# Expert stage: the low-half split of the early U tiles moves from the Vector engine to GpSimd

A Trainium2 kernel in raw Bass, reviewed for correctness before it was run.

## The reference

~~~python
import jax
import jax.numpy as jnp
from jax import lax
import numpy as np
D_MODEL = 1024
BATCH = 1
SEQ = 512
DEPTH = 1
HEAD_DIM = 64
RWKV_WIDTH = D_MODEL // 2
RWKV_HEADS = RWKV_WIDTH // HEAD_DIM
ATTN_WIDTH = D_MODEL - RWKV_WIDTH
ATTN_HEADS = ATTN_WIDTH // HEAD_DIM
MIX_WIDTH = RWKV_WIDTH + ATTN_WIDTH
DECAY_RANK = 64
ICLR_RANK = 64
GATE_RANK = 128
RWKV_SPLITS = (RWKV_WIDTH, 2 * RWKV_WIDTH, 3 * RWKV_WIDTH, 3 * RWKV_WIDTH + DECAY_RANK, 3 * RWKV_WIDTH + DECAY_RANK + ICLR_RANK)
RWKV_COLS = 3 * RWKV_WIDTH + DECAY_RANK + ICLR_RANK + GATE_RANK
IN_COLS = RWKV_COLS + 3 * ATTN_WIDTH
DILATED_PATTERNS = ((128, 1), (512, 4), (2048, 16))
ROPE_THETA = 10000.0
PEER_HEADS = 8
PEER_N_KEYS = 128
PEER_N_EXPERTS = PEER_N_KEYS * PEER_N_KEYS
PEER_QUERY_DIM = 256
PEER_SUBKEY_DIM = PEER_QUERY_DIM // 2
PEER_TOPK = 16
PEER_TOKEN_BLOCK = 128
RMS_EPS = 1e-6
GN_EPS = 64e-5
kernel_name = 'hybrid_rwkv7_dilated_attn_peer'
def rms_norm(x, g):
    xf = x.astype(jnp.float32)
    y = xf * lax.rsqrt(jnp.mean(xf * xf, axis=-1, keepdims=True) + RMS_EPS)
    return (y * g.astype(jnp.float32)).astype(x.dtype)
def rope(x):
    s, dh = x.shape[1], x.shape[-1]
    inv_freq = ROPE_THETA ** (-jnp.arange(0, dh, 2, dtype=jnp.float32) / dh)
    ang = jnp.arange(s, dtype=jnp.float32)[:, None] * inv_freq[None, :]
    cos = jnp.cos(ang)[None, :, None, :]
    sin = jnp.sin(ang)[None, :, None, :]
    xf = x.astype(jnp.float32)
    x1, x2 = xf[..., : dh // 2], xf[..., dh // 2:]
    return jnp.concatenate([x1 * cos - x2 * sin, x1 * sin + x2 * cos], axis=-1).astype(x.dtype)
def rwkv7_time_mix(z, mu, w0, w_up, a0, a_up, g_up, k_k, k_a, r_k, gn_w, gn_b):
    f32 = jnp.float32
    b, s, _ = z.shape
    zf = z.astype(f32)
    z_prev = jnp.pad(zf, ((0, 0), (1, 0), (0, 0)))[:, :-1]
    zm = zf + (z_prev - zf) * mu.astype(f32)
    r, k, v, wd, ad, gd = jnp.split(zm, RWKV_SPLITS, axis=-1)
    w_log = -jax.nn.softplus(-(w0.astype(f32) + jnp.tanh(wd) @ w_up.astype(f32))) - 0.5
    decay = jnp.exp(-jnp.exp(w_log))
    a = jax.nn.sigmoid(a0.astype(f32) + ad @ a_up.astype(f32))
    g = jax.nn.sigmoid(gd) @ g_up.astype(f32)
    def heads(t):
        return t.reshape(b, s, RWKV_HEADS, HEAD_DIM)
    kk = heads(k * k_k.astype(f32))
    kk = kk / jnp.maximum(jnp.sqrt(jnp.sum(kk * kk, axis=-1, keepdims=True)), 1e-12)
    k = k * (1.0 + (a - 1.0) * k_a.astype(f32))
    r_h, k_h, v_h, w_h, a_h = heads(r), heads(k), heads(v), heads(decay), heads(a)
    def step(state, inp):
        r_t, w_t, k_t, v_t, a_t, b_t = inp
        sa = jnp.einsum('bhij,bhj->bhi', state, a_t)
        state = (state * w_t[:, :, None, :] + sa[..., None] * b_t[:, :, None, :]
                 + v_t[..., None] * k_t[:, :, None, :])
        return state, jnp.einsum('bhij,bhj->bhi', state, r_t)
    xs = tuple(jnp.moveaxis(t, 1, 0) for t in (r_h, w_h, k_h, v_h, -kk, kk * a_h))
    state0 = jnp.zeros((b, RWKV_HEADS, HEAD_DIM, HEAD_DIM), f32)
    _, y = lax.scan(step, state0, xs)
    y = jnp.moveaxis(y, 0, 1)
    mean = jnp.mean(y, axis=-1, keepdims=True)
    var = jnp.mean(jnp.square(y - mean), axis=-1, keepdims=True)
    y = ((y - mean) * lax.rsqrt(var + GN_EPS)).reshape(b, s, RWKV_WIDTH) * gn_w.astype(f32) + gn_b.astype(f32)
    bonus = jnp.sum(r_h * k_h * r_k.astype(f32), axis=-1, keepdims=True) * v_h
    return ((y + bonus.reshape(b, s, RWKV_WIDTH)) * g).astype(z.dtype)
def dilated_window_partial(q, k, v, window, dilation):
    f32 = jnp.float32
    b, s, h, dh = q.shape
    n = window // dilation
    span = dilation * n
    sp = -(-s // span) * span
    nb = sp // span
    def to_blocks(t):
        t = jnp.pad(t.astype(f32), ((0, 0), (0, sp - s), (0, 0), (0, 0)))
        t = jnp.moveaxis(t.reshape(b, sp // dilation, dilation, h, dh), 2, 1)
        return t.reshape(b, dilation, nb, n, h, dh)
    def with_prev(t):
        prev = jnp.pad(t, ((0, 0), (0, 0), (1, 0), (0, 0), (0, 0), (0, 0)))[:, :, :-1]
        return jnp.concatenate([prev, t], axis=3)
    qb = to_blocks(q)
    kw = with_prev(to_blocks(k))
    vw = with_prev(to_blocks(v))
    scores = jnp.einsum('brnqhd,brnkhd->brnhqk', qb, kw) * (dh ** -0.5)
    qi = jnp.arange(n)[:, None]
    ki = jnp.arange(2 * n)[None, :]
    dist = n + qi - ki
    band = (dist >= 0) & (dist <= n)
    valid = band[None] & ((jnp.arange(nb)[:, None, None] > 0) | (ki[None] >= n))
    scores = jnp.where(valid[None, None, :, None], scores, -jnp.inf)
    m = jnp.max(scores, axis=-1)
    p = jnp.exp(scores - m[..., None])
    l = jnp.sum(p, axis=-1)
    num = jnp.einsum('brnhqk,brnkhd->brnqhd', p, vw)
    def from_blocks(t):
        rest = t.shape[4:]
        t = jnp.moveaxis(t.reshape(b, dilation, sp // dilation, *rest), 1, 2)
        return t.reshape(b, sp, *rest)[:, :s]
    return from_blocks(num), from_blocks(jnp.moveaxis(m, 3, 4)), from_blocks(jnp.moveaxis(l, 3, 4))
def dilated_mixture_attention(z):
    b, s, _ = z.shape
    q, k, v = jnp.split(z, 3, axis=-1)
    q = rope(q.reshape(b, s, ATTN_HEADS, HEAD_DIM))
    k = rope(k.reshape(b, s, ATTN_HEADS, HEAD_DIM))
    v = v.reshape(b, s, ATTN_HEADS, HEAD_DIM)
    parts = [dilated_window_partial(q, k, v, w, d) for (w, d) in DILATED_PATTERNS]
    m_all = jnp.stack([p[1] for p in parts])
    wts = jnp.exp(m_all - jnp.max(m_all, axis=0))
    num = sum(p[0] * wts[i][..., None] for i, p in enumerate(parts))
    den = sum(p[2] * wts[i] for i, p in enumerate(parts))
    return (num / den[..., None]).reshape(b, s, ATTN_WIDTH).astype(z.dtype)
def peer_ffn(x, w_q, sub_keys, u_tab, v_tab):
    f32 = jnp.float32
    b, s, d = x.shape
    q = jnp.einsum('bsd,dq->bsq', x, w_q).reshape(b, s, PEER_HEADS, 2, PEER_SUBKEY_DIM)
    scores = jnp.einsum('bshcq,ckq->bshck', q.astype(f32), sub_keys.astype(f32))
    top_s, top_i = lax.top_k(scores, PEER_TOPK)
    cand_s = (top_s[..., 0, :, None] + top_s[..., 1, None, :]).reshape(b, s, PEER_HEADS, PEER_TOPK * PEER_TOPK)
    cand_i = (top_i[..., 0, :, None] * PEER_N_KEYS + top_i[..., 1, None, :]).reshape(b, s, PEER_HEADS, PEER_TOPK * PEER_TOPK)
    best_s, pos = lax.top_k(cand_s, PEER_TOPK)
    expert = jnp.take_along_axis(cand_i, pos, axis=-1)
    gate = jax.nn.softmax(best_s, axis=-1).astype(x.dtype)
    t = b * s
    nblk = t // PEER_TOKEN_BLOCK
    xb = x.reshape(nblk, PEER_TOKEN_BLOCK, d)
    eb = expert.reshape(nblk, PEER_TOKEN_BLOCK, PEER_HEADS, PEER_TOPK)
    gb = gate.reshape(nblk, PEER_TOKEN_BLOCK, PEER_HEADS, PEER_TOPK)
    def eval_block(args):
        xc, ec, gc = args
        u = u_tab[ec]
        act = jax.nn.gelu(jnp.einsum('cd,chkd->chk', xc, u), approximate=False)
        return jnp.einsum('chk,chkd->cd', act * gc, v_tab[ec])
    y = lax.map(eval_block, (xb, eb, gb))
    return y.reshape(b, s, d)
def setup_inputs(seed: int = 0) -> dict:
    key = jax.random.key(seed)
    ks = jax.random.split(key, 22)
    L, D = DEPTH, D_MODEL
    f32 = jnp.float32
    def nrm(k, shape, scale):
        return jax.random.normal(k, shape, f32) * scale
    return {
        'x': nrm(ks[0], (BATCH, SEQ, D), 1.0),
        'norm_mix': 1.0 + nrm(ks[1], (L, D), 0.02),
        'w_in': nrm(ks[2], (L, D, IN_COLS), D ** -0.5),
        'rwkv_mu': jax.random.uniform(ks[3], (L, RWKV_COLS), f32),
        'rwkv_w0': jax.random.uniform(ks[4], (L, RWKV_WIDTH), f32, -6.0, -1.0),
        'rwkv_w_up': nrm(ks[5], (L, DECAY_RANK, RWKV_WIDTH), 0.1),
        'rwkv_a0': nrm(ks[6], (L, RWKV_WIDTH), 0.1),
        'rwkv_a_up': nrm(ks[7], (L, ICLR_RANK, RWKV_WIDTH), 0.5 * ICLR_RANK ** -0.5),
        'rwkv_g_up': nrm(ks[8], (L, GATE_RANK, RWKV_WIDTH), GATE_RANK ** -0.5),
        'rwkv_k_k': 0.85 + nrm(ks[9], (L, RWKV_WIDTH), 0.02),
        'rwkv_k_a': 1.0 + nrm(ks[10], (L, RWKV_WIDTH), 0.02),
        'rwkv_r_k': nrm(ks[11], (L, RWKV_HEADS, HEAD_DIM), 0.1),
        'rwkv_gn_w': 1.0 + nrm(ks[12], (L, RWKV_WIDTH), 0.02),
        'rwkv_gn_b': nrm(ks[13], (L, RWKV_WIDTH), 0.02),
        'w_out': nrm(ks[14], (L, MIX_WIDTH, D), MIX_WIDTH ** -0.5),
        'norm_ffn': 1.0 + nrm(ks[15], (L, D), 0.02),
        'peer_w_q': nrm(ks[16], (L, D, PEER_HEADS * PEER_QUERY_DIM), D ** -0.5),
        'peer_sub_keys': nrm(ks[17], (L, 2, PEER_N_KEYS, PEER_SUBKEY_DIM), PEER_SUBKEY_DIM ** -0.5),
        'peer_u': nrm(ks[18], (L, PEER_N_EXPERTS, D), D ** -0.5),
        'peer_v': nrm(ks[19], (L, PEER_N_EXPERTS, D), 0.5),
        'norm_final': 1.0 + nrm(ks[20], (D,), 0.02),
    }
def reference(x, norm_mix, w_in, rwkv_mu, rwkv_w0, rwkv_w_up, rwkv_a0, rwkv_a_up, rwkv_g_up,
              rwkv_k_k, rwkv_k_a, rwkv_r_k, rwkv_gn_w, rwkv_gn_b, w_out, norm_ffn,
              peer_w_q, peer_sub_keys, peer_u, peer_v, norm_final):
    h = x
    for layer in range(DEPTH):
        xn = rms_norm(h, norm_mix[layer])
        z = jnp.einsum('bsd,dc->bsc', xn, w_in[layer])
        y_rwkv = rwkv7_time_mix(z[..., :RWKV_COLS], rwkv_mu[layer], rwkv_w0[layer], rwkv_w_up[layer],
                                rwkv_a0[layer], rwkv_a_up[layer], rwkv_g_up[layer], rwkv_k_k[layer],
                                rwkv_k_a[layer], rwkv_r_k[layer], rwkv_gn_w[layer], rwkv_gn_b[layer])
        y_attn = dilated_mixture_attention(z[..., RWKV_COLS:])
        mixed = jnp.concatenate([y_rwkv, y_attn], axis=-1)
        h = h + jnp.einsum('bsm,md->bsd', mixed, w_out[layer])
        h = h + peer_ffn(rms_norm(h, norm_ffn[layer]), peer_w_q[layer], peer_sub_keys[layer],
                         peer_u[layer], peer_v[layer])
    return rms_norm(h, norm_final)
_drawn_inputs = setup_inputs
def setup_inputs(seed=0):
    import zlib
    import numpy as np
    out = dict(_drawn_inputs(seed))
    spreads = {}
    factors = {}
    for name, (base, spread) in spreads.items():
        noise = np.random.default_rng([zlib.crc32(name.encode()), seed]).standard_normal(out[name].shape)
        drawn = base * np.exp(spread * noise) if base else spread * noise
        out[name] = jnp.asarray(drawn.astype(out[name].dtype))
    for name, factor in factors.items():
        out[name] = (out[name] * factor).astype(out[name].dtype)
    return out
~~~

## The kernel before

This version passed the check below.

Parts that the change does not touch are left out, as marked.

~~~python
from contextlib import ExitStack
import concourse.bass as bass
import concourse.mybir as mybir
import numpy as np
F32 = mybir.dt.float32
F32R = mybir.dt.float32r
U32 = mybir.dt.uint32
ALU = mybir.AluOpType
ACT = mybir.ActivationFunctionType
AX = mybir.AxisListType.X
P = 128
D = 1024
T = 512
KT = D // P
TT = T // P
HD = 64
HP = 4
C = 64
NCH = T // C
NRW = 14
NQK = 8
NV = 4
NWIN = NRW + NQK + NV
PH = 8
TOPK = 16
NKEY = 128
NCAND = 64
RAW = 6
RQ = 4
SPL = 3
KAPPA = float(np.exp(-0.5))
RMS_EPS = 1e-6
GN_EPS = 64e-5
LOWEST = -3.0e38
GT = TT - 1
TD = GT * P
SW = 64
NSW = TD // SW
NSEL = PH * TOPK
NEARLY = 24
NMID = 28
NAHEAD = NEARLY + NMID
NLATE = NKEY - NAHEAD
# ... lines 44 to 48 left out
ROUTE_TILES = route_tiles()
CONST_COLS = {}
LATE_CONSTS = ("ident", "iota", "row_starts")
def build_constants():
# ... lines 53 to 64 left out
    put("iota", np.tile(np.arange(P), (P, 1)))
    starts = [0, 16, 24, 32, 40, 44, 48, 52] + list(range(56, 64))
    put("row_starts", np.tile(starts, (P, 1)))
# ... lines 68 to 89 left out
    put("keep", np.tile((np.arange(T) % C != 0), (P, 1)))
# ... lines 91 to 99 left out
NCONST = max(b for _, b in CONST_COLS.values())
NKEEP = CONST_COLS["late"][1]
PARAM_COLS = {}
# ... lines 103 to 107 left out
NPARAM = _at
# ... lines 109 to 120 left out
def next_stage(nc, S):
    for s in S.cleared:
        nc.release_semaphore(s)
# ... lines 124 to 142 left out
def project(nc, S, dram):
    sem = S.sem
    with ExitStack() as ctx:
        def sb(name, shape, dt=F32):
            return ctx.enter_context(nc.sbuf_tensor(name, shape, dt))
# ... lines 148 to 184 left out
        @block.gpsimd
        def _(pool):
            st = Steps(pool, S.own_pool, S.counts)
            st.do(pool.memset(zb[:, :, 0:1], 0.0), s_zero)
            st.do(pool.memset(S.q_padded[:, :, :], 0.0), s_zero)
        @block.scalar
        def _(act):
# ... lines 192 to 215 left out
        def _(dve):
# ... lines 217 to 224 left out
            def take(n):
# ... lines 226 to 235 left out
                st.settle()
                st.do(v.tensor_tensor(zd[:, n % 2, :], z_prev, z, ALU.subtract))
                st.settle()
                st.do(v.scalar_tensor_tensor(S.zm[:, n, :], zd[:, n % 2, :], S.param("mu", n), z, ALU.mult, ALU.add))
# ... lines 240 to 253 left out
            for n in range(NWIN):
                dve.wait_ge(s_hi, n + 1)
                st.do(v.tensor_tensor(w_lo[:, n % SPL, :], raw[:, n % RAW, :], w_hi[:, n % SPL, :].bitcast(F32),
                                      ALU.subtract), s_lo)
                if n == 0:
                    for k in range(KT):
                        dve.wait_ge(s_xhi, k + 1)
                        st.do(v.scalar_tensor_tensor(xn_lo[:, k, :], xt[:, k, :], S.param("g_mix", k),
                                                     xn_hi[:, k, :].bitcast(F32), ALU.mult, ALU.subtract), s_xlo)
                if n == SPL - 1:
                    inverse_rms()
# ... lines 265 to 317 left out
def attend(nc, S, dram):
    sem = S.sem
    with ExitStack() as ctx:
        def sb(name, shape, dt=F32):
            return ctx.enter_context(nc.sbuf_tensor(name, shape, dt))
# ... lines 323 to 331 left out
        NU = 8 * TT
# ... lines 333 to 424 left out
def prepare(nc, S, dram):
    sem = S.sem
    with ExitStack() as ctx:
        def sb(name, shape, dt=F32):
            return ctx.enter_context(nc.sbuf_tensor(name, shape, dt))
# ... lines 430 to 438 left out
        R, K, V, WA, G = S.zm[:, 0:4, :], S.zm[:, 4:8, :], S.zm[:, 8:12, :], S.zm[:, 12, :], S.zm[:, 13, :]
# ... lines 440 to 498 left out
        @block.gpsimd
        def _(pool):
            st = Steps(pool, S.own_pool, S.counts)
            st.do(pool.tensor_scalar(omka[:, :], S.param_all("k_a"), -1.0, 1.0, ALU.mult, ALU.add), s_pd)
            pool.wait_ge(s_k, 1)
            st.do(pool.tensor_tensor(tmp[:, :, :], R, K, ALU.mult), s_rk)
        @block.vector
        def _(dve):
# ... lines 507 to 530 left out
            st.settle()
            st.do(v.tensor_tensor(prev[:, :, :], cum[:, :, :], sw[:, :, :], ALU.subtract), s_prev)
            for j in range(HP):
                dve.wait_ge(s_invb, j + 1)
# ... lines 535 to 557 left out
def norm_step(S, dve, v, st, step, half):
# ... lines 559 to 566 left out
    elif step == 1:
        st.do(v.tensor_tensor(y, y, bc(mean, 2, HD), ALU.subtract))
    elif step == 2:
        st.do(v.tensor_tensor(sq, y, y, ALU.mult))
# ... lines 571 to 579 left out
def scan(nc, S, dram):
    sem = S.sem
    with ExitStack() as ctx:
        def sb(name, shape, dt=F32):
            return ctx.enter_context(nc.sbuf_tensor(name, shape, dt))
        HC = NCH // 2
# ... lines 586 to 611 left out
        NL = 5
# ... lines 613 to 618 left out
        @block.gpsimd
        def _(pool):
            st = Steps(pool, S.own_pool, S.counts)
            for buf in (bbd, kbd, lbd, rbtbd, aktbd, rktbd, abd, rbd):
                st.do(pool.memset(buf[:, :, :, :], 0.0), s_zero)
            st.do(pool.memset(st_s[:, 0, :, :], 0.0), s_zero)
            for ch in range(NCH):
                pool.wait_ge(s_tt0, 2 * (ch + 1))
                st.do(pool.tensor_tensor(ttbd[:, ch % HC], ttbd[:, ch % HC], bc(S.const("ident"), 1, HP), ALU.add),
                      s_eye)
            bonus = S.zm[:, 0:HP, :]
            st.do(pool.tensor_tensor(bonus, bonus, bc(S.param_all("gn_b"), 2, T), ALU.add))
        @block.tensor
        def _(pe):
# ... lines 633 to 852 left out
def normalise_heads(nc, S, dram):
    sem = S.sem
    s_tr = sem("n_tr")
    with nc.Block() as block:
        M = S.mixed
# ... lines 858 to 902 left out
def mix(nc, S, dram):
    sem = S.sem
    with ExitStack() as ctx:
        def sb(name, shape, dt=F32):
            return ctx.enter_context(nc.sbuf_tensor(name, shape, dt))
# ... lines 908 to 953 left out
        def _(dve):
            st = Steps(dve, S.own_dve, S.counts)
            v = nc.vector
            for k in range(KT):
                dve.wait_ge(s_mhi, k + 1)
                st.do(v.tensor_tensor(mx_lo[:, k, :], S.mixed[:, k, :], mx_hi[:, k, :].bitcast(F32), ALU.subtract),
                      s_mlo)
                dve.wait_ge(s_hi, k + 1)
                st.do(v.tensor_tensor(w_lo[:, k % SPL, :], raw[:, k % 4, :], w_hi[:, k % SPL, :].bitcast(F32),
                                      ALU.subtract), s_lo)
            dve.wait_ge(s_x, 16)
            for o in range(8):
# ... lines 966 to 979 left out
            for k in range(KT):
                dve.wait_ge(s_thi, k + 1)
                st.do(v.scalar_tensor_tensor(S.xn_lo[:, k, :], S.ps[:, k, :], S.param("g_ffn", k),
                                             S.xn_hi[:, k, :].bitcast(F32), ALU.mult, ALU.subtract), s_tlo)
        @block.tensor
        def _(pe):
# ... lines 986 to 1002 left out
def route(nc, S, dram):
    sem = S.sem
    NM = PH // 2
    TH = 2 * TT
    order = ROUTE_TILES
    NW = len(order)
# ... lines 1009 to 1012 left out
    with ExitStack() as ctx:
        def sb(name, shape, dt=F32):
            return ctx.enter_context(nc.sbuf_tensor(name, shape, dt))
# ... lines 1016 to 1055 left out
        @block.gpsimd
        def _(pool):
            st = Steps(pool, S.own_pool, S.counts)
            def weigh(m):
                for w in range(2):
                    pool.wait_ge(s_eq, 2 * m + w + 1)
                    x = wide[w][:, :, :].rearrange("p (h k) b -> p h k b", k=TOPK)
                    st.do(pool.tensor_tensor(x, x, bc((delta[:, :, :], keyf[:, 1, :, :])[w], 2, TOPK), ALU.mult),
                          s_mul)
            for n in range(NW):
                pool.wait_ge(s_hi, n + 1)
                st.do(pool.tensor_tensor(w_lo[:, n % SPL, :], raw[:, n % RQ, :], w_hi[:, n % SPL, :].bitcast(F32),
                                         ALU.subtract), s_lo)
                for m, after in enumerate((12, 19, 26)):
                    if n == after:
# ... lines 1071 to 1147 left out
        def _(dve):
# ... lines 1149 to 1151 left out
            def mark(m):
# ... lines 1153 to 1166 left out
                st.do(v.tensor_tensor(delta[:, :, 1:TOPK], keyf[:, 0, :, 1:TOPK], keyf[:, 0, :, 0:TOPK - 1],
                                      ALU.subtract), s_eq)
                st.do(v.tensor_copy(posf[:, 1:3, :], bits[:, :, :]))
                st.do(v.tensor_scalar(acc[:, 1, :], posf[:, 0, :], 16.0, None, ALU.is_lt))
                st.settle()
                st.do(v.tensor_tensor(posf[:, 2, :], posf[:, 2, :], posf[:, 1, :], ALU.subtract))
                st.settle()
                st.do(v.scalar_tensor_tensor(acc[:, 0, :], posf[:, 0, :], 40.0, posf[:, 2, :], ALU.is_ge, ALU.mult))
# ... lines 1175 to 1178 left out
                st.settle()
                st.do(v.tensor_tensor(posf[:, 1, :], posf[:, 0, :], acc[:, 0, :], ALU.subtract))
                st.settle()
                st.do(v.tensor_tensor(posf[:, 1, :], posf[:, 1, :], acc[:, 1, :], ALU.mult))
# ... lines 1183 to 1191 left out
            for h in range(PH):
# ... lines 1193 to 1224 left out
                if h % 2:
# ... lines 1226 to 1231 left out
                    if m == NM - 1:
                        bst = best[:, :, :, :].rearrange("p t h k -> p (t h) k")
                        st.do(v.tensor_tensor(ex[:, :, :], bst, bc(bst[:, :, 0], 2, TOPK), ALU.subtract), s_sub)
                    mark(m)
            st.settle()
            for w, table in ((1, keyf[:, 1, :, :]), (0, delta[:, :, :])):
                x = wide[w][:, :, :].rearrange("p (h k) b -> p h k b", k=TOPK)
                st.do(v.tensor_tensor(x, x, bc(table, 2, TOPK), ALU.mult))
                st.settle()
                add_up(NM - 1, w)
            dve.wait_ge(s_e, 1)
            st.do(v.tensor_reduce(small[:, :], ex[:, :, :], AX, ALU.add))
            st.settle()
            st.do(v.reciprocal(small[:, :], small[:, :]))
            st.settle()
            st.do(v.tensor_tensor(tab[:, 2, :, :].rearrange("p t (h k) -> p (t h) k", h=PH), ex[:, :, :],
                                  bc(small[:, :], 2, TOPK), ALU.mult), s_keys)
            st.do(v.scalar_tensor_tensor(acc[:, 0, :], tab[:, 0, GT, :], float(NKEY), tab[:, 1, GT, :],
                                         ALU.mult, ALU.add))
            st.settle()
            st.do(v.tensor_copy(S.expert[:, :], acc[:, 0, :]))
            st.do(v.tensor_copy(S.gate_tok[:, :], tab[:, 2, GT, :]))
def experts(nc, S, dram):
    sem = S.sem
    UR, SB = RQ, len(ROUTE_TILES)
    VR = 3
    GR, GN = 2, 4
    HR = 3
    GB = 3
    LAG = TOPK + 8
    BATCH = TOPK
    Q = 8
    R = 3
    NSTEP = TD // Q
    PER = SW // Q
    with ExitStack() as ctx:
        def sb(name, shape, dt=F32):
            return ctx.enter_context(nc.sbuf_tensor(name, shape, dt))
        u_raw = S.wq_raw
        u_hi = sb("u_hi", [P, 2, D], F32R)
        u_lo = sb("u_lo", [P, 2, D], F32R)
        ahead = sb("hidden_ahead_tile", [P, HR, TD])
        h_sel = sb("hidden_selected", [P, NSEL])
        a_sel = sb("act_selected", [P, NSEL])
        ss = sb("o_ss", [P, TT])
        minus_row = S.mixed[:, 4, :]
        with ExitStack() as building:
            def sg(name, shape):
                return building.enter_context(nc.sbuf_tensor(name, shape, F32))
            rows = [sg(f"onehot_rows{i}", [P, Q, NKEY]) for i in range(R)]
            cols = [sg(f"gated_cols{i}", [P, Q, NKEY]) for i in range(R)]
            stage = [sg(f"gate_stage{i}", [P, NKEY, SW]) for i in range(2)]
        v_raw = sb("v_raw", [P, VR, D])
        u_sel = sb("u_selected", [P, GB, D])
        v_hi = sb("v_hi", [P, 2, D], F32R)
        v_lo = sb("v_lo", [P, 2, D], F32R)
        products = sb("dot_products", [P, 2, D], mybir.dt.bfloat16)
        gates = sb("gates", [P, GR, NSW, GN, SW])
        act_g = sb("hidden", [P, 2, TD])
        a_hi = sb("a_hi", [P, 2, TD], F32R)
        a_lo = sb("a_lo", [P, 2, TD], F32R)
        v_sel = sb("v_selected", [P, GB, D])
        final_sq = sb("final_squares", [P, D])
        s_u = S.wq_in
        s_v = [sem(f"e_v{i}") for i in range(VR)]
        s_g = [sem(f"e_g{i}") for i in range(GR)]
        s_store = [sem(f"e_store{i}") for i in range(HR)]
        s_back = [sem(f"e_back{i}") for i in range(HR)]
        s_uhi, s_ulo, s_h, s_gelu, s_gated, s_ahi, s_alo = (sem("e_uhi"), sem("e_ulo"), sem("e_h"), sem("e_gelu"),
                                                            sem("e_gated"), sem("e_ahi"), sem("e_alo"))
        s_vhi, s_vlo, s_o, s_acc = sem("e_vhi"), sem("e_vlo"), sem("e_o"), sem("e_acc")
        s_ss, s_norm, s_sc, s_out = sem("e_ss"), sem("e_norm"), sem("e_sc"), sem("e_out")
        s_usel = [sem(f"e_usel{i}") for i in range(GB)]
        s_vsel = [sem(f"e_vsel{i}") for i in range(GB)]
        s_dot, s_act, s_mul, s_sum = sem("e_dot"), sem("e_act"), sem("e_mul"), sem("e_sum")
        s_cols, s_rows, s_rows_act, s_dist = sem("w_cols"), sem("w_rows"), sem("w_rows_act"), sem("w_dist")
        s_minus, s_used, s_taken = sem("w_minus"), sem("w_used"), sem("w_taken")
        s_written = [sem(f"w_written{i}") for i in range(2)]
        block = ctx.enter_context(nc.Block())
        u_rows = dram["u_rows"]
        v_rows = dram["v"].rearrange("i j d -> (i j) d")
        tab = S.tab
        NH = NMID + NLATE
        def tile_of(n):
            return NAHEAD + n if n < NLATE else n - NLATE
        def out_bank(t, d):
            return 2 + 2 * t + d
        def steps_before(n):
            if n <= NLATE:
                return n * 8 // 5
            return min(NLATE * 8 // 5 + (n - NLATE) * 3 // 4, NSEL + LAG)
        def by_act(r):
            return r % 4 == 3
        def written(eng):
            for e in range(2):
                eng.wait_ge(s_written[e], 16 * (NSW // 2))
        @block.sync
        def _(sp):
            def load_u(m):
                if m >= UR and m < NH:
                    sp.wait_ge(s_ulo, m - UR + 1)
                    sp.dma_start(u_raw[:, (SB + m) % UR, :], dram["u_t"][:, NEARLY + m, :]).then_inc(
                        s_u[(SB + m) % UR], 16)
            def load_v(n):
                if n >= VR:
                    sp.wait_ge(s_vlo, n - VR + 1)
                sp.dma_start(v_raw[:, n % VR, :], dram["v"][:, tile_of(n), :]).then_inc(s_v[n % VR], 16)
            def load_gates(g):
                if g >= GR:
                    sp.wait_ge(s_gated, GN * (g - GR + 1))
                j = tile_of(GN * g)
                sp.dma_start(gates[:, g % GR, :, :, :], dram["gates_in"][:, :, j:j + GN, :]).then_inc(s_g[g % GR], 16)
            def load_hidden(n):
                m = n - NLATE
                if m >= HR:
                    sp.wait_ge(s_gated, n - HR + 1)
                sp.dma_start(ahead[:, m % HR, :], dram["hidden"][m]).then_inc(s_back[m % HR], 16)
            for r in range(NSTEP):
                if r % 2 == 1:
                    load_u(r // 2 + UR)
                if r % PER == PER - 1:
                    s = r // PER
                    sp.wait_ge(s_taken, r + 1)
                    sp.dma_start(dram["gates"][s], stage[s % 2][:, :, :]).then_inc(s_written[s % 2], 16)
            sp.wait_ge(s_used, NSTEP)
            load_v(0)
            load_v(1)
            for m in range(NSTEP // 2 + UR, NMID + UR):
                load_u(m)
            written(sp)
            load_gates(0)
            for k in range(HR):
                sp.wait_ge(s_store[k], 16 * len(range(k, NMID, HR)))
            for n in range(NKEY):
                if n % GN == 0 and n + GN < NKEY:
                    load_gates(n // GN + 1)
                load_u(NMID + UR + n)
                if n + 2 < NKEY:
                    load_v(n + 2)
                if NLATE <= n + 2 < NKEY:
                    load_hidden(n + 2)
            for t in (GT, *range(GT)):
                i = (t + 1) % TT
                sp.wait_ge(s_sc, i + 1)
                sp.dma_start(dram["out"][t * P:(t + 1) * P, :], S.h[:, t, :]).then_inc(s_out, 16)
            sp.wait_ge(s_out, 16 * TT)
        @block.gpsimd
        def _(pool):
            pool.wait_ge(s_used, NSTEP)
            for i in range(NSEL + LAG):
                if i < NSEL:
                    if i >= GB:
                        pool.wait_ge(s_dot, i - GB + 1)
                    pool.indirect_dma_start(u_sel[:, i % GB, :], None, u_rows,
                                            bass.IndirectOffsetOnAxis(S.expert[:, i:i + 1], 0)).then_inc(
                                                s_usel[i % GB], 16)
                k = i - LAG
                if k == 0:
                    written(pool)
                if k >= 0:
                    if k >= GB:
                        pool.wait_ge(s_sum, k - GB + 1)
                    pool.indirect_dma_start(v_sel[:, k % GB, :], None, v_rows,
                                            bass.IndirectOffsetOnAxis(S.expert[:, k:k + 1], 0)).then_inc(
                                                s_vsel[k % GB], 16)
        @block.scalar
        def _(act):
            def split_u(m):
                if m < NH:
                    act.wait_ge(s_u[(SB + m) % UR], 16 * ((SB + m) // UR + 1))
                    if m >= 2:
                        act.wait_ge(s_h, m - 1)
                    act.activation(u_hi[:, m % 2, :], u_raw[:, (SB + m) % UR, :], ACT.Copy).then_inc(s_uhi, 1)
            def mark_rows(r):
                act.wait_ge(s_used, r - R + 1)
                for q in range(Q):
                    act.activation(rows[r % R][:, q, :], S.const("iota"), ACT.Abs,
                                   bias=minus_row[:, r * Q + q:r * Q + q + 1]).then_inc(s_dist, 1)
                act.wait_ge(s_dist, Q * (r // 4 + 1))
                act.activation(rows[r % R][:, :, :], rows[r % R][:, :, :], ACT.Relu, bias=1.0,
                               scale=-1.0).then_inc(s_rows_act, 1)
            def take_gates(r):
                s = r // PER
                if s >= 2 and r % PER == 0:
                    act.wait_ge(s_written[s % 2], 16 * (s // 2))
                act.wait_ge(s_used, r + 1)
                at = r % PER * Q
                act.activation(stage[s % 2][:, :, at:at + Q].rearrange("p j t -> p t j"),
                               S.ps[:, 2 + 2 * (r % R):4 + 2 * (r % R), :].rearrange("p b (t j) -> p (b t) j", j=NKEY),
                               ACT.Copy).then_inc(s_taken, 1)
            def run_ahead(m):
                act.wait_ge(s_h, m + 1)
                if m >= HR:
                    act.wait_ge(s_store[m % HR], 16 * (m // HR))
                act.activation(ahead[:, m % HR, :], S.ps[:, m % 2, 0:TD], ACT.Gelu).then_inc(s_gelu, 1)
            def store(m):
                act.wait_ge(s_gelu, m + 1)
                act.dma_start(dram["hidden"][NEARLY + m], ahead[:, m % HR, :]).then_inc(s_store[m % HR], 16)
            def selected(b):
                act.wait_ge(s_dot, BATCH * (b + 1))
                x = slice(b * BATCH, (b + 1) * BATCH)
                act.activation(a_sel[:, x], h_sel[:, x], ACT.Gelu).then_inc(s_act, 1)
            def square(t):
                act.activation(final_sq[:, :], S.h[:, t, :], ACT.Square, accum_out=ss[:, t:t + 1]).then_inc(s_ss, 1)
            def root(i, t):
                act.wait_ge(s_norm, 2 * i + 1)
                act.activation(ss[:, t:t + 1], ss[:, t:t + 1], ACT.Sqrt).then_inc(s_norm, 1)
            split_u(0)
            split_u(1)
            act.wait_ge(s_minus, 1)
            run_ahead(0)
            split_u(2)
            store(0)
            for r in range(NSTEP):
                take_gates(r)
                if by_act(r + 2):
                    mark_rows(r + 2)
                if r % 2 == 1:
                    m = r // 2 + 1
                    run_ahead(m)
                    split_u(m + 2)
                    store(m)
            for m in range(NSTEP // 2 + 1, NMID):
                run_ahead(m)
                split_u(m + 2)
                store(m)
            dots = 0
            for n in range(NKEY):
                if n < NLATE:
                    act.wait_ge(s_h, NMID + n + 1)
                    if n == 0:
                        written(act)
                    if n >= 2:
                        act.wait_ge(s_alo, n - 1)
                    act.activation(act_g[:, n % 2, :], S.ps[:, (NMID + n) % 2, 0:TD], ACT.Gelu).then_inc(s_gelu, 1)
                    split_u(NMID + n + 2)
                act.wait_ge(s_v[n % VR], 16 * (n // VR + 1))
                if n >= 2:
                    act.wait_ge(s_o, n - 1)
                act.activation(v_hi[:, n % 2, :], v_raw[:, n % VR, :], ACT.Copy).then_inc(s_vhi, 1)
                act.wait_ge(s_gated, n + 1)
                act.activation(a_hi[:, n % 2, :], act_g[:, n % 2, :], ACT.Copy).then_inc(s_ahi, 1)
                while dots < NSEL // BATCH and steps_before(n + 1) >= BATCH * (dots + 1) + 2:
                    selected(dots)
                    dots += 1
            act.wait_ge(s_sum, NSEL)
            square(GT)
            root(0, GT)
            for t in range(GT):
                act.wait_ge(s_acc, 2 * (t + 1))
                act.wait_ge(s_ss, t + 1)
                square(t)
                root(t + 1, t)
        @block.vector
        def _(dve):
            v = nc.vector
            def split_u(m):
                if m < NH:
                    dve.wait_ge(s_uhi, m + 1)
                    if m >= 2:
                        dve.wait_ge(s_h, m - 1)
                    v.tensor_tensor(u_lo[:, m % 2, :], u_raw[:, (SB + m) % UR, :], u_hi[:, m % 2, :].bitcast(F32),
                                    ALU.subtract).then_inc(s_ulo, 1)
            def one_hot(r):
                if r >= R:
                    dve.wait_ge(s_used, r - R + 1)
                for q in range(Q):
                    tok = r * Q + q
                    v.tensor_scalar(cols[r % R][:, q, :], S.const("iota"), tab[:, 1, tok:tok + 1],
                                    tab[:, 2, tok:tok + 1], ALU.is_equal, ALU.mult).then_inc(s_cols, 1)
                if not by_act(r):
                    v.tensor_tensor(rows[r % R][:, :, :], bc(S.const("iota"), 1, Q),
                                    bc(tab[:, 0, r * Q:(r + 1) * Q], 2, NKEY), ALU.is_equal).then_inc(s_rows, 1)
            def dot(i):
                dve.wait_ge(s_usel[i % GB], 16 * (i // GB + 1))
                if i >= 2:
                    dve.wait_ge(s_dot, i - 1)
                v.tensor_tensor_reduce(products[:, i % 2, :], u_sel[:, i % GB, :], S.xn_tok[:, :], 1.0, 0.0, ALU.mult,
                                       ALU.add, h_sel[:, i:i + 1]).then_inc(s_dot, 1)
            def combine(k):
                b = k // BATCH
                if k % BATCH == 0:
                    x = slice(b * BATCH, (b + 1) * BATCH)
                    dve.wait_ge(s_act, b + 1)
                    v.tensor_tensor(a_sel[:, x], a_sel[:, x], S.gate_tok[:, x], ALU.mult).then_inc(s_mul, 1)
                    dve.wait_ge(s_mul, b + 1)
                dve.wait_ge(s_vsel[k % GB], 16 * (k // GB + 1))
                if k:
                    dve.wait_ge(s_sum, k)
                v.scalar_tensor_tensor(S.h[:, GT, :], v_sel[:, k % GB, :], a_sel[:, k:k + 1], S.h[:, GT, :], ALU.mult,
                                       ALU.add).then_inc(s_sum, 1)
            v.tensor_scalar(minus_row[:, 0:TD], tab[:, 0, 0:TD], -1.0, None, ALU.mult).then_inc(s_minus, 1)
            split_u(0)
            split_u(1)
            for r in range(NSTEP):
                one_hot(r)
                if r % 2 == 1:
                    split_u(r // 2 + 2)
            for m in range(NSTEP // 2 + 2, NMID + 1):
                split_u(m)
            written(dve)
            for n in range(NKEY):
                p = n % 2
                if n < NLATE:
                    split_u(NMID + n + 1)
                some = range(steps_before(n), steps_before(n + 1))
                for i in some:
                    if i < NSEL:
                        dot(i)
                if n < NLATE:
                    dve.wait_ge(s_gelu, NMID + n + 1)
                    hidden = act_g[:, p, :]
                else:
                    m = n - NLATE
                    dve.wait_ge(s_alo, n - 1)
                    dve.wait_ge(s_back[m % HR], 16 * (m // HR + 1))
                    hidden = ahead[:, m % HR, :]
                g = n // GN
                dve.wait_ge(s_g[g % GR], 16 * (g // GR + 1))
                v.tensor_tensor(act_g[:, p, :].rearrange("p (s t) -> p s t", t=SW),
                                hidden.rearrange("p (s t) -> p s t", t=SW), gates[:, g % GR, :, n % GN, :],
                                ALU.mult).then_inc(s_gated, 1)
                dve.wait_ge(s_vhi, n + 1)
                v.tensor_tensor(v_lo[:, p, :], v_raw[:, n % VR, :], v_hi[:, p, :].bitcast(F32),
                                ALU.subtract).then_inc(s_vlo, 1)
                dve.wait_ge(s_ahi, n + 1)
                v.tensor_tensor(a_lo[:, p, :], act_g[:, p, :], a_hi[:, p, :].bitcast(F32),
                                ALU.subtract).then_inc(s_alo, 1)
                for i in some:
                    if i >= LAG:
                        combine(i - LAG)
            st = Steps(dve, S.own_dve, S.counts)
            def final_norm(i, t):
                r = ss[:, t:t + 1]
                dve.wait_ge(s_ss, i + 1)
                st.do(v.tensor_scalar(r, r, 1.0 / D, RMS_EPS, ALU.mult, ALU.add))
                st.settle()
                st.do(v.reciprocal(r, r), s_norm)
                dve.wait_ge(s_norm, 2 * i + 2)
                st.do(v.scalar_tensor_tensor(S.h[:, t, :], S.h[:, t, :], r, S.g_final[:, :], ALU.mult, ALU.mult), s_sc)
            final_norm(0, GT)
            dve.wait_ge(s_o, NKEY)
            for t in range(GT):
                for d in range(2):
                    w = slice(d * T, (d + 1) * T)
                    v.tensor_tensor(S.h[:, t, w], S.h[:, t, w], S.ps[:, out_bank(t, d), :], ALU.add).then_inc(s_acc, 1)
                if t:
                    final_norm(t, t - 1)
            final_norm(GT, GT - 1)
        @block.tensor
        def _(pe):
            def hidden(m):
                pe.wait_ge(s_ulo, m + 1)
                if m >= 2:
                    pe.wait_ge(s_gelu, m - 1)
                for k in range(KT):
                    w = slice(k * P, (k + 1) * P)
                    last = three_pass(nc, S.ps[:, m % 2, 0:TD], u_hi[:, m % 2, w], u_lo[:, m % 2, w],
                                      S.xn_hi[:, k, 0:TD], S.xn_lo[:, k, 0:TD], k == 0, k == KT - 1)
                last.then_inc(s_h, 1)
            def place(r):
                if by_act(r):
                    pe.wait_ge(s_rows_act, r // 4 + 1)
                else:
                    pe.wait_ge(s_rows, r - r // 4 + 1)
                if r >= R:
                    pe.wait_ge(s_taken, r - R + 1)
                for q in range(Q):
                    pe.wait_ge(s_cols, Q * r + q + 1)
                    b, at = divmod(q * P, T)
                    last = nc.tensor.matmul(S.ps[:, 2 + 2 * (r % R) + b, at:at + P], rows[r % R][:, q, :],
                                            cols[r % R][:, q, :], start=True, stop=True)
                last.then_inc(s_used, 1)
            def outputs(n):
                pe.wait_ge(s_vlo, n + 1)
                pe.wait_ge(s_alo, n + 1)
                if n == 0:
                    pe.wait_ge(s_taken, NSTEP)
                p = n % 2
                for t in range(GT):
                    x = slice(t * P, (t + 1) * P)
                    for d in range(2):
                        w = slice(d * T, (d + 1) * T)
                        last = three_pass(nc, S.ps[:, out_bank(t, d), :], a_hi[:, p, x], a_lo[:, p, x],
                                          v_hi[:, p, w], v_lo[:, p, w], n == 0, n == NKEY - 1)
                last.then_inc(s_o, 1)
            hidden(0)
            for r in range(NSTEP):
                place(r)
                if r % 2 == 1:
                    hidden(r // 2 + 1)
            for m in range(NSTEP // 2 + 1, NMID):
                hidden(m)
            for n in range(NKEY):
                if n < NLATE:
                    hidden(NMID + n)
                if n:
                    outputs(n - 1)
            outputs(NKEY - 1)
def build(nc, dram):
    with ExitStack() as ctx:
        def sb(name, shape, dt=F32):
            return ctx.enter_context(nc.sbuf_tensor(name, shape, dt))
        S = Shared()
        S.counts = {}
        S.stage, S.cleared = [], []
        def stage_sem(name):
            S.stage.append(nc.alloc_semaphore(name=name))
            return S.stage[-1]
        S.sem = lambda name: ctx.enter_context(nc.semaphore(name))
        S.wq_in = [S.sem(f"q_raw{i}") for i in range(RQ)]
        S.y_var_ready, S.y_std_ready, S.y_normed, S.y_taken = (S.sem("n_var"), S.sem("n_std"), S.sem("n_y"),
                                                               S.sem("n_taken"))
        S.own_dve, S.own_act, S.own_pool = S.sem("own_dve"), S.sem("own_act"), S.sem("own_pool")
        S.sem = stage_sem
        S.ps = ctx.enter_context(nc.psum_tensor("ps", [P, 8, 512], F32))
        S.consts_late = sb("consts_late", [P, NKEEP])
        S.params = sb("params", [P, NPARAM])
        S.g_final = sb("g_final", [P, D])
        def const(name):
            a, b = CONST_COLS[name]
            return S.consts_late[:, a:b] if b <= NKEEP else S.consts[:, a - NKEEP:b - NKEEP]
        S.const = const
        S.param = lambda name, j: S.params[:, PARAM_COLS[name][0] + j:PARAM_COLS[name][0] + j + 1]
        S.param_all = lambda name: S.params[:, PARAM_COLS[name][0]:PARAM_COLS[name][1]]
        with ExitStack() as front:
            def sf(name, shape, dt=F32):
                return front.enter_context(nc.sbuf_tensor(name, shape, dt))
            S.mixed = sf("mixed", [P, KT, T])
            S.q_padded = S.mixed
            with ExitStack() as rwkv:
                def sr(name, shape, dt=F32):
                    return rwkv.enter_context(nc.sbuf_tensor(name, shape, dt))
                S.consts = sr("consts", [P, NCONST - NKEEP])
                S.up = sr("up_weights", [P, 3, T])
                S.zm = sr("z_mixed", [P, NRW, T])
                with ExitStack() as attn:
                    S.qk = attn.enter_context(nc.sbuf_tensor("qk", [P, NQK, T], F32))
                    S.v_tok = attn.enter_context(nc.sbuf_tensor("v_tok", [P, TT, T], F32))
                    project(nc, S, dram)
                    next_stage(nc, S)
                    attend(nc, S, dram)
                    next_stage(nc, S)
                S.gate = sr("gate", [P, HP, T])
                S.v_chunk = sr("v_chunk", [P, NCH, HP, HD])
# ... lines 1677 to 1702 left out
def kernel(**inputs):
# ... lines 1704 to 1738 left out
    dram = {k: nc.dram_tensor(f"in_{k}", v.shape, mybir.dt.from_np(v.dtype), kind="ExternalInput").ap()
            for k, v in arrays.items()}
    dram["out"] = nc.dram_tensor("out_h", (T, D), F32, kind="ExternalOutput").ap()
    gates = nc.dram_tensor("gate_matrix", (NSW, P, NKEY, SW), F32, kind="Internal").ap()
    dram["gates"] = gates
    dram["gates_in"] = gates.rearrange("s p j t -> p s j t")
    dram["hidden"] = nc.dram_tensor("hidden_ahead", (NAHEAD, P, TD), F32, kind="Internal").ap()
# ... lines 1746 to 1749 left out
~~~

## The change

While the gate matrix is being built, the Vector engine is busy writing one-hot rows and gated columns, and it also subtracts the rounded half of each U tile. GpSimd is idle until the gathers start, so the first `NMID` subtractions go there, with the same waits and the same `s_ulo` increments. The Vector engine keeps the later tiles from `split_u(NMID)` on, so the tensor engine and the loads see the same running count as before.

~~~diff
--- before.py
+++ after.py
@@ -1376,8 +1376,14 @@
                 sp.dma_start(dram["out"][t * P:(t + 1) * P, :], S.h[:, t, :]).then_inc(s_out, 16)
             sp.wait_ge(s_out, 16 * TT)
         @block.gpsimd
         def _(pool):
+            for m in range(NMID):
+                pool.wait_ge(s_uhi, m + 1)
+                if m >= 2:
+                    pool.wait_ge(s_h, m - 1)
+                pool.tensor_tensor(u_lo[:, m % 2, :], u_raw[:, (SB + m) % UR, :], u_hi[:, m % 2, :].bitcast(F32),
+                                   ALU.subtract).then_inc(s_ulo, 1)
             pool.wait_ge(s_used, NSTEP)
             for i in range(NSEL + LAG):
                 if i < NSEL:
                     if i >= GB:
@@ -1520,16 +1526,11 @@
                     dve.wait_ge(s_sum, k)
                 v.scalar_tensor_tensor(S.h[:, GT, :], v_sel[:, k % GB, :], a_sel[:, k:k + 1], S.h[:, GT, :], ALU.mult,
                                        ALU.add).then_inc(s_sum, 1)
             v.tensor_scalar(minus_row[:, 0:TD], tab[:, 0, 0:TD], -1.0, None, ALU.mult).then_inc(s_minus, 1)
-            split_u(0)
-            split_u(1)
             for r in range(NSTEP):
                 one_hot(r)
-                if r % 2 == 1:
-                    split_u(r // 2 + 2)
-            for m in range(NSTEP // 2 + 2, NMID + 1):
-                split_u(m)
+            split_u(NMID)
             written(dve)
             for n in range(NKEY):
                 p = n % 2
                 if n < NLATE:
~~~

## The check

The check is the build for the chip, then a run in the instruction-level simulator with its race detector on. The run must end, and the outputs must be finite and agree with the reference within bounds. The ways it can end:

A. it passes
B. a data race: two accesses to the same memory (SBUF, PSUM or DRAM) that nothing orders, a PSUM bank conflict among them
C. a semaphore race: a wait that different increments can meet, or an increment or clear that is not ordered with a wait and can change what the wait sees
D. deadlock or hang: instructions wait on each other for ever, whether the build finds the cycle, the simulator stops, or the run times out
E. NaN or inf turns up in an output or on the way
F. wrong values: finite, but they differ from the reference by more than the check allows
G. a read of memory that was never written or still holds another tile's data, or an access out of bounds
H. the build refuses the kernel: no space, an operand or instruction that the hardware rules do not allow, or a check of the builder such as low-precision accumulation
I. the chip stops the program with an error

## The review, before the run

Sizes first. TD = 384, NSTEP = 48, NMID = 28, NLATE = 76, NH = 104, UR = 4. GpSimd now runs m = 0..27 and the Vector engine runs m = 28..103. The total on `s_ulo` is still 104.

**Operand rules.** `pool.tensor_tensor` reads `u_raw` and `u_hi` and writes `u_lo`, all in SBUF. The route stage already does the same subtraction on GpSimd for `w_lo`. The arithmetic is unchanged, so numerics are safe.

**u_raw.** The scalar engine waits on `s_u` before it increments `s_uhi`, and GpSimd waits `s_uhi >= m + 1`, so the loaded bytes are visible. A slot is reloaded after `sp.wait_ge(s_ulo, m - UR + 1)`. This is sound only while a count of k means that tiles 0..k-1 are split.

**u_hi and u_lo, two slots each.** The scalar engine rewrites `u_hi[m % 2]` after `s_h >= m - 1`. GpSimd rewrites `u_lo[m % 2]` after the same count. `hidden(m - 2)` itself waited for `s_ulo`, so reuse is ordered under the same condition on the count.

**Deadlock.** GpSimd waits only for `s_uhi` and `s_h` before its old `s_used` wait. `hidden(0)` needs GpSimd m = 0, which needs only the scalar engine's `split_u(0)`. `hidden(27)` needs m = 27, which needs `s_h >= 26`. `load_u(28..31)` need counts 25..28. The gathers start later but feed nothing before the late loop. No cycle was found.

**Aliased memory.** `u_sel` is still filled only after `s_used >= NSTEP`. `rows` and `cols` have been consumed by then, and the tensor engine's waits cover their writers. This is safe.

**The s_ulo count at the handover.** This place deserves the least trust. Before the change one in-order engine made every increment, so value k named a particular tile. Now two engines increment it. The question is whether the Vector engine's m = 28 is ordered after GpSimd's m = 27.

- GpSimd m = 27 needs `s_uhi >= 28` and `s_h >= 26`.
- Vector m = 28 needs `s_uhi >= 29` and `s_h >= 27`.
- `s_h >= 27` means `hidden(26)` ended. That waited `s_ulo >= 27`, which covers GpSimd tiles 0..26 only.
- `s_uhi >= 29` comes from the scalar engine's `split_u(28)`. That follows `run_ahead(26)`, which waits `s_h >= 27`, and a load that waited `s_ulo >= 25`. Neither implies GpSimd m = 27.
- The Vector engine's earlier waits are on `s_used`. `place(47)` precedes `hidden(24)` on the tensor engine, so they add nothing.

The two increments are therefore concurrent. With 27 on the semaphore, either one can make it 28. The waits that want 28 are `pe.wait_ge(s_ulo, m + 1)` in `hidden(27)` and `load_u(31)` on the sync queue.

If the Vector engine comes first, `hidden(27)` can read `u_lo[:, 1, :]` while GpSimd is writing it. `load_u(31)` can also overwrite the `u_raw` slot that GpSimd is still reading, because (SB + 31) % 4 equals (SB + 27) % 4.

In likely timing GpSimd wins. Its subtract can overlap `hidden(26)`, whereas the Vector engine must wait for that hidden and then for `run_ahead(26)` and `split_u(28)`. Wrong numbers in the run itself are thus unlikely. The ordering still rests on speed alone, and a detector that looks at ordering should reject the shared semaphore.

Contrast `s_rows` and `s_rows_act`, which give each engine its own count. Contrast also `s_norm`, whose two incrementing engines alternate through waits on each other. The new handover has neither protection.

**Later counts.** After the handover only the Vector engine increments, and `s_h` orders its later tiles. The one unordered pair is m = 27 and m = 28.

Chances: A 14%, B 9%, C 72%, D 1%, E 0.5%, F 1%, G 1%, H 1%, I 0.5%.

Forecast: C

## The result

The version failed with a semaphore race.

~~~text
SemaphoreRace: DVE (I-10962) increments semaphore 244:e_ulo from 28 to 29 and is not ordered after SP (I-7231)'s wait for it >= 28, which can be met by Pool (I-7887) (incremented it to 28) and also by this update: on hardware the wait may pass after either.
~~~

## The repair

A later version passed the same check. Against the failing version:

~~~diff
--- before.py
+++ after.py
@@ -1299,43 +1299,46 @@
         s_back = [sem(f"e_back{i}") for i in range(HR)]
         s_uhi, s_ulo, s_h, s_gelu, s_gated, s_ahi, s_alo = (sem("e_uhi"), sem("e_ulo"), sem("e_h"), sem("e_gelu"),
                                                             sem("e_gated"), sem("e_ahi"), sem("e_alo"))
         s_vhi, s_vlo, s_o, s_acc = sem("e_vhi"), sem("e_vlo"), sem("e_o"), sem("e_acc")
         s_ss, s_norm, s_sc, s_out = sem("e_ss"), sem("e_norm"), sem("e_sc"), sem("e_out")
         s_usel = [sem(f"e_usel{i}") for i in range(GB)]
         s_vsel = [sem(f"e_vsel{i}") for i in range(GB)]
         s_dot, s_act, s_mul, s_sum = sem("e_dot"), sem("e_act"), sem("e_mul"), sem("e_sum")
         s_cols, s_rows, s_rows_act, s_dist = sem("w_cols"), sem("w_rows"), sem("w_rows_act"), sem("w_dist")
+        s_ulo_pool = sem("e_ulo_pool")
         s_minus, s_used, s_taken = sem("w_minus"), sem("w_used"), sem("w_taken")
         s_written = [sem(f"w_written{i}") for i in range(2)]
         block = ctx.enter_context(nc.Block())
         u_rows = dram["u_rows"]
         v_rows = dram["v"].rearrange("i j d -> (i j) d")
         tab = S.tab
         NH = NMID + NLATE
         def tile_of(n):
             return NAHEAD + n if n < NLATE else n - NLATE
         def out_bank(t, d):
             return 2 + 2 * t + d
         def steps_before(n):
             if n <= NLATE:
                 return n * 8 // 5
             return min(NLATE * 8 // 5 + (n - NLATE) * 3 // 4, NSEL + LAG)
+        def low_done(m):
+            return (s_ulo_pool, m + 1) if m < NMID else (s_ulo, m - NMID + 1)
         def by_act(r):
             return r % 4 == 3
         def written(eng):
             for e in range(2):
                 eng.wait_ge(s_written[e], 16 * (NSW // 2))
         @block.sync
         def _(sp):
             def load_u(m):
                 if m >= UR and m < NH:
-                    sp.wait_ge(s_ulo, m - UR + 1)
+                    sp.wait_ge(*low_done(m - UR))
                     sp.dma_start(u_raw[:, (SB + m) % UR, :], dram["u_t"][:, NEARLY + m, :]).then_inc(
                         s_u[(SB + m) % UR], 16)
             def load_v(n):
                 if n >= VR:
                     sp.wait_ge(s_vlo, n - VR + 1)
                 sp.dma_start(v_raw[:, n % VR, :], dram["v"][:, tile_of(n), :]).then_inc(s_v[n % VR], 16)
             def load_gates(g):
                 if g >= GR:
                     sp.wait_ge(s_gated, GN * (g - GR + 1))
@@ -1376,19 +1379,19 @@
                 sp.dma_start(dram["out"][t * P:(t + 1) * P, :], S.h[:, t, :]).then_inc(s_out, 16)
             sp.wait_ge(s_out, 16 * TT)
         @block.gpsimd
         def _(pool):
             for m in range(NMID):
                 pool.wait_ge(s_uhi, m + 1)
                 if m >= 2:
                     pool.wait_ge(s_h, m - 1)
                 pool.tensor_tensor(u_lo[:, m % 2, :], u_raw[:, (SB + m) % UR, :], u_hi[:, m % 2, :].bitcast(F32),
-                                   ALU.subtract).then_inc(s_ulo, 1)
+                                   ALU.subtract).then_inc(s_ulo_pool, 1)
             pool.wait_ge(s_used, NSTEP)
             for i in range(NSEL + LAG):
                 if i < NSEL:
                     if i >= GB:
                         pool.wait_ge(s_dot, i - GB + 1)
                     pool.indirect_dma_start(u_sel[:, i % GB, :], None, u_rows,
                                             bass.IndirectOffsetOnAxis(S.expert[:, i:i + 1], 0)).then_inc(
                                                 s_usel[i % GB], 16)
                 k = i - LAG
@@ -1576,19 +1579,19 @@
                 for d in range(2):
                     w = slice(d * T, (d + 1) * T)
                     v.tensor_tensor(S.h[:, t, w], S.h[:, t, w], S.ps[:, out_bank(t, d), :], ALU.add).then_inc(s_acc, 1)
                 if t:
                     final_norm(t, t - 1)
             final_norm(GT, GT - 1)
         @block.tensor
         def _(pe):
             def hidden(m):
-                pe.wait_ge(s_ulo, m + 1)
+                pe.wait_ge(*low_done(m))
                 if m >= 2:
                     pe.wait_ge(s_gelu, m - 1)
                 for k in range(KT):
                     w = slice(k * P, (k + 1) * P)
                     last = three_pass(nc, S.ps[:, m % 2, 0:TD], u_hi[:, m % 2, w], u_lo[:, m % 2, w],
                                       S.xn_hi[:, k, 0:TD], S.xn_lo[:, k, 0:TD], k == 0, k == KT - 1)
                 last.then_inc(s_h, 1)
             def place(r):
                 if by_act(r):
~~~

## Which parts matter

Each of these was run through the same check:

- only the part of the repair at lines 1308 to 1308 (from `s_minus, s_used, s_taken = sem("w_minus"), sem("w_used"), sem("w_taken`) of the failing version: failed with a semaphore race, as before
- the repair without its part at lines 1332 to 1332 (from `sp.wait_ge(s_ulo, m - UR + 1)`) of the failing version: deadlocked ("DeadlockException: Deadlock detected! / simulate(): machine quiescent with 17 timeline(s) still parked — deadlock: /   core 0 I-10591: parked on SemWait { wait: SyncWait { sync_type: semaphore, id: 129, ant_name: Some("w_used"), wait_mode: sem_ge_imm, wait_value: Some(8), wait_reg: None }, receive_overhead_ns: 7 }")
- the repair without its part at lines 1385 to 1385 (from `ALU.subtract).then_inc(s_ulo, 1)`) of the failing version: deadlocked ("DeadlockException: Deadlock detected! / simulate(): machine quiescent with 53 timeline(s) still parked — deadlock: /   core 0 I-10523: parked on SemWait { wait: SyncWait { sync_type: semaphore, id: 129, ant_name: Some("w_used"), wait_mode: sem_ge_imm, wait_value: Some(1), wait_reg: None }, receive_overhead_ns: 7 }")
- the repair without its part at lines 1585 to 1585 (from `pe.wait_ge(s_ulo, m + 1)`) of the failing version: deadlocked ("DeadlockException: Deadlock detected! / simulate(): machine quiescent with 53 timeline(s) still parked — deadlock: /   core 0 I-10523: parked on SemWait { wait: SyncWait { sync_type: semaphore, id: 129, ant_name: Some("w_used"), wait_mode: sem_ge_imm, wait_value: Some(1), wait_reg: None }, receive_overhead_ns: 7 }")

## Why

The failing version gives `s_ulo` two incrementing engines. GpSimd does `ALU.subtract).then_inc(s_ulo, 1)` for `for m in range(NMID)`, that is tiles 0 to 27. The Vector engine's `split_u` still ends in `.then_inc(s_ulo, 1)` and now starts at `split_u(NMID)`, tile 28. The waits still read the count as a tile number: `sp.wait_ge(s_ulo, m - UR + 1)` and `pe.wait_ge(s_ulo, m + 1)`.

That reading holds only if GpSimd's tile 27 always comes before the Vector engine's tile 28, and no line orders the two. The Vector engine at tile 28 waits `s_uhi >= 29` and `s_h >= 27`.

- `s_h >= 27` means `hidden(26)` ended. That call waited `s_ulo >= 27`, which covers tiles 0 to 26.
- `s_uhi >= 29` comes from the scalar engine's `split_u(28)`. It follows `run_ahead(26)`, which waits `s_h >= 27`, and the load of tile 28, which waited `s_ulo >= 25`.

So with 27 on the semaphore, either engine may make it 28.

The tool's message fits by count. On the sync queue `m - UR + 1 = 28` has one solution, `load_u(31)`. GpSimd's 28th increment is tile 27, "incremented it to 28". The Vector engine's first increment is tile 28, "from 28 to 29". Nothing places that increment after the sync engine's wait, since the Vector engine needs only the load of tile 28, three loads earlier in that queue. Had the Vector engine come first, it would have met the same wait.

`hidden(27)` waits for the same value, so by reading it has the same ambiguity. The tool named only the sync wait.

The repair gives GpSimd its own semaphore, `s_ulo_pool`, and adds `low_done(m)`. For tiles below `NMID` it returns `(s_ulo_pool, m + 1)`, and from `NMID` on `(s_ulo, m - NMID + 1)`. Each semaphore again has one in-order writer. `load_u(31)` and `hidden(27)` now wait for `(s_ulo_pool, 28)`, which only GpSimd's tile 27 can meet. This is a cure, because it restores the guarantee the two waits were meant to give.

The runs of parts show that the declaration alone changes nothing, and that the increment and both waits must move together.

- **Without the change at the sync wait**, `load_u(4)` waits `s_ulo >= 1`, which only the Vector engine's tile 28 now supplies, after its whole `one_hot` loop. With no load of tile 4, the scalar engine stops in `split_u(4)`, inside its trip r = 3. It never reaches `mark_rows(7)` in trip 5, so `place(7)` never runs. The Vector engine parks in `one_hot(10)`, whose wait is `w_used >= 8`, ahead of its `split_u(28)`. That matches the printed wait.
- **Without the change at GpSimd's increment**, `hidden(0)` waits on an `s_ulo_pool` that never moves. `place(0)` stands behind it, so `one_hot(3)` parks on `w_used >= 1`.
- **Without the change at the tensor engine's wait**, `hidden(0)` waits `s_ulo >= 1`, due only from the Vector engine after its loop. That loop parks in `one_hot(3)`, waiting for `place(0)`, which stands behind `hidden(0)`.

The `low_done` definition was not run apart from its callers. The arithmetic, the waits before GpSimd's subtraction and the later gathers are not part of the fault.

The evidence does not settle whether the wrong engine ever comes first in time. In the simulated run GpSimd reached 28 first. No run shows wrong numbers.

## On a chip

It could do harm: the Trainium skill's architecture page says the engines run in parallel and are ordered only by semaphores, so the count of 28 could come from the Vector engine while GpSimd is still on tile 27. `hidden(27)` could then read an unfinished `u_lo` slot, or `load_u(31)` could overwrite a `u_raw` slot still being read. This rests on that page and the code; no chip run is shown, and in the simulated order GpSimd was first.

## The review in hindsight

The review named the fault and the letter. The deciding step was the list under "The s_ulo count at the handover". It worked out what GpSimd's tile 27 and the Vector engine's tile 28 each wait for, followed `s_h >= 27` and `s_uhi >= 29` back to their sources, and found that neither reaches tile 27. It also named `load_u(31)`, the wait the tool then reported.

One closing claim is too strong: "`s_h` orders its later tiles. The one unordered pair is m = 27 and m = 28." Tile 29 on the Vector engine waits `s_h >= 28`, which comes from `hidden(27)`, and that call's own wait for 28 is one of the ambiguous ones. If the Vector engine's tile 28 meets it, tile 29 can also run ahead of GpSimd's tile 27. In code order `split_u(NMID + n + 1)` at n = 0 stands before `dot(0)`, the first Vector wait on a GpSimd gather, so nothing earlier stops it.

## What to carry to other kernels

When part of a loop moves to another engine, check every semaphore that the loop increments: a count names a particular tile only while one in-order engine makes all the increments, or while waits chain the writers together. At the handover, follow the second engine's first increment back through its waits and see whether they reach the first engine's last one. If they do not, give each engine its own semaphore, and move the increments and all the waits together; here a new declaration alone left the race, and leaving out any one of the three moved lines deadlocked.
